# A change to a kernel

A Trainium2 kernel in raw Bass. Each change is traced through the code before it is run; then its result is given, and at the end why.

## The inputs

From the reference program:

~~~python
D_MODEL = 1024
BATCH = 1
SEQ = 1024
DEPTH = 2
DEC_BATCH = 8
DEC_SEQ = 8
PAST_LEN = 1024
PAGE_SIZE = 128
H_A = 4
DH_A = D_MODEL // 8
W_A = H_A * DH_A
CHUNK_A = 64
DH = 64
ROT_DIM = DH // 4
ROPE_THETA = 500000.0
BLK = 128
DIL_WINDOWS = (128, 512, 2048)
DIL_RATES = (1, 4, 16)
N_DIL = 3
H_B = D_MODEL // (2 * DH)
W_B = H_B * DH
H_C = D_MODEL // DH
KV_C = 2
WIN_C = 128
D_FF = 4 * D_MODEL
N_AB = (DEPTH + 1) // 2
N_C = DEPTH // 2
ALPHA = (2.0 * DEPTH) ** 0.25
BETA = (8.0 * DEPTH) ** -0.25
LN_EPS = 1e-5
IN_AB = 4 * W_A + 2 * H_A + 3 * N_DIL * W_B
OUT_AB = W_A + W_B
IN_C = (H_C + 2 * KV_C) * DH
OUT_C = H_C * DH
kernel_name = 'hybrid_mlstm_dilated_swa_decoder_step'
_drawn_inputs = setup_inputs
def setup_inputs(seed: int = 0) -> dict:
    key = jax.random.key(seed)
    ks = jax.random.split(key, 24)
    def nrm(k, shape, scale):
        return jax.random.normal(k, shape, jnp.float32) * scale
    b_gate = jnp.concatenate([nrm(ks[10], (N_AB, H_A), 0.1),
                              jnp.linspace(3.0, 6.0, H_A, dtype=jnp.float32)[None, :] + nrm(ks[11], (N_AB, H_A), 0.1)], axis=-1)
    return {
        'x_prompt': nrm(ks[0], (BATCH, SEQ, D_MODEL), 1.0),
        'x_sample': nrm(ks[1], (DEC_BATCH, DEC_SEQ, D_MODEL), 1.0),
        'state_mlstm_C': nrm(ks[2], (N_AB, DEC_BATCH, H_A, DH_A, DH_A), DH_A ** -0.5),
        'state_mlstm_n': nrm(ks[3], (N_AB, DEC_BATCH, H_A, DH_A), 0.5),
        'state_mlstm_m': nrm(ks[4], (N_AB, DEC_BATCH, H_A), 1.0),
        'cache_dil1_kv': nrm(ks[5], (N_AB, DEC_BATCH, min(DIL_WINDOWS[0], PAST_LEN), 2, H_B, DH), 1.0),
        'cache_dil2_kv': nrm(ks[6], (N_AB, DEC_BATCH, min(DIL_WINDOWS[1], PAST_LEN), 2, H_B, DH), 1.0),
        'cache_dil3_kv': nrm(ks[7], (N_AB, DEC_BATCH, min(DIL_WINDOWS[2], PAST_LEN), 2, H_B, DH), 1.0),
        'cache_swa_kv': nrm(ks[8], (N_C, DEC_BATCH, min(WIN_C, PAST_LEN), 2, KV_C, DH), 1.0),
        'w_in_ab': nrm(ks[9], (N_AB, D_MODEL, IN_AB), D_MODEL ** -0.5),
        'b_gate_ab': b_gate,
        'w_out_ab': nrm(ks[12], (N_AB, OUT_AB, D_MODEL), BETA * OUT_AB ** -0.5),
        'w_in_c': nrm(ks[13], (N_C, D_MODEL, IN_C), D_MODEL ** -0.5),
        'sinks_c': nrm(ks[14], (N_C, H_C), 0.5),
        'w_out_c': nrm(ks[15], (N_C, OUT_C, D_MODEL), BETA * OUT_C ** -0.5),
        'ln1_g': 1.0 + nrm(ks[16], (DEPTH, D_MODEL), 0.05),
        'ln1_b': nrm(ks[17], (DEPTH, D_MODEL), 0.02),
        'ln2_g': 1.0 + nrm(ks[18], (DEPTH, D_MODEL), 0.05),
        'ln2_b': nrm(ks[19], (DEPTH, D_MODEL), 0.02),
        'w_up': nrm(ks[20], (DEPTH, D_MODEL, D_FF), D_MODEL ** -0.5),
        'w_down': nrm(ks[21], (DEPTH, D_FF, D_MODEL), BETA * D_FF ** -0.5),
    }
def setup_inputs(seed=0):
    import zlib
    import numpy as np
    out = dict(_drawn_inputs(seed))
    spreads = {}
    factors = {'sinks_c': 8.0}
    for name, (base, spread) in spreads.items():
        noise = np.random.default_rng([zlib.crc32(name.encode()), seed]).standard_normal(out[name].shape)
        drawn = base * np.exp(spread * noise) if base else spread * noise
        out[name] = __import__('jax').numpy.asarray(drawn.astype(out[name].dtype))
    for name, factor in factors.items():
        out[name] = (out[name] * factor).astype(out[name].dtype)
    return out
~~~

## The kernel

This version passes the check below. Parts that the changes do not touch are left out, as marked.

~~~python
from contextlib import ExitStack
import numpy as np
import concourse.bass as bass
from concourse import mybir
F32 = mybir.dt.float32
F32R = mybir.dt.float32r
ALU = mybir.AluOpType
ACT = mybir.ActivationFunctionType
AX = mybir.AxisListType
P = 128
D = 1024
KT = D // P
SEQ = 1024
NT = SEQ // P
BD, TD = 8, 8
NS = BD * TD
# ... lines 17 to 19 left out
HB, DH = 8, 64
WB = HB * DH
NG = 3
# ... lines 23 to 26 left out
HC, KVC = 16, 2
# ... lines 28 to 35 left out
def constants():
# ... lines 37 to 82 left out
    at, cols = {}, 0
    for name, a in c.items():
        at[name] = (cols, a.shape[1])
# ... lines 86 to 91 left out
    def __init__(self, sem, per=1, credit=0, pre=0):
        self.sem, self.per, self.credit, self.pre = sem, per, credit, pre
    def done(self, n, c=0, back=0):
        return n * self.per + (self.credit + self.pre + c + 1 - back)
def hold(eng):
    eng.nop(nofuse=True)
class Phase:
    def __init__(self, nc, env):
        self.nc, self.env, self.stack, self.given = nc, env, ExitStack(), []
    def enter_context(self, manager):
        self.given.append(self.stack.enter_context(manager))
        return self.given[-1]
    def __enter__(self):
        self.env["sems"] = self
        return self
    def clear_spent(self, sp):
        if self.env["spent"]:
            for s in self.env["spent"].given:
                sp.sem_clear(s)
# ... lines 111 to 115 left out
def own_semaphores(phase):
# ... lines 117 to 134 left out
class Banks:
    def __init__(self, sem, pools, order):
        self.full_sem, self.free_sem, self.at, used = [], [], {}, {}
        for b in range(sum(pools.values())):
            self.full_sem.append(sem(f"full{b}"))
            self.free_sem.append(sem(f"free{b}"))
# ... lines 141 to 143 left out
        turn = dict.fromkeys(pools, 0)
        for key, pool in order:
            b = first[pool] + turn[pool] % pools[pool]
# ... lines 147 to 152 stand in the diff
    def free(self, *key):
        b, before = self.at[key]
        return self.free_sem[b], before + 1
    def empty(self, *key):
        b, before = self.at[key]
        return self.free_sem[b], before
@own_semaphores
def attention(nc, env, name, groups, cfg):
    H, QW, KW, swa = cfg["heads"], cfg["qw"], cfg["kw"], cfg["sinks"] is not None
    CHUNKS, SLOTS = cfg["chunks"], cfg["slots"]
    ZW = sum(w for w, _ in CHUNKS)
    COL = [sum(w for w, _ in CHUNKS[:c]) for c in range(len(CHUNKS))]
    NCH = len(CHUNKS)
# ... lines 166 to 169 left out
    PAIRS = H // 2
# ... lines 171 to 183 left out
    def rows_of(n):
        return P if n % TILES < NT else NS
# ... lines 186 to 221 left out
    with ExitStack() as ctx:
        def sb(nm, shape, dt=F32):
            return ctx.enter_context(nc.sbuf_tensor(f"{name}_{nm}", shape, dt))
        def ps(nm):
            return ctx.enter_context(nc.psum_tensor(f"{name}_{nm}", [P, 512], F32))
        def sem(nm):
            return env["sems"].enter_context(nc.semaphore(f"{name}_{nm}"))
# ... lines 229 to 232 left out
        xT = [[sb(f"xT{i}_{x}", [P, KT, P], F32R) for x in ("hi", "lo")] for i in range(2)]
        w_parts = [sb(f"w_{x}", [P, KT, ZW], F32R) for x in ("hi", "lo")]
# ... lines 235 to 247 left out
        psum = [ps(f"ps_{'aaaabbcc'[b]}{b}") for b in range(8)]
        banks = Banks(sem, {"a": 4, "b": 2, "c": 2}, uses())
        def bank(*key):
            return psum[banks.at[key][0]]
        def staged(g, c):
# ... lines 253 to 255 left out
            at = SLOTS[(g * NCH + c) % len(SLOTS)]
            return cfg["w"][:, :, at:at + CHUNKS[c][0]]
        x_loaded = [sem(f"x_loaded{i}") for i in range(2)]
# ... lines 259 to 281 left out
        with nc.Block() as block:
            @block.sync
            def _(sp):
                def load_x(n):
                    g, i = group(n), n % TILES
                    if i == NT:
                        sp.dma_start(xn[n % 2][0:NS, :], cfg["xs"]).then_inc(x_loaded[n % 2], 16)
                        return
                    parts = row_tiles(cfg["x"], g["rate"], i // 2, i % 2)
                    for dst, src in zip(halves(xn[n % 2][:, :], parts), parts):
                        sp.dma_start(dst, src).then_inc(x_loaded[n % 2], 16)
# ... lines 293 to 319 left out
                env["sems"].clear_spent(sp)
# ... lines 321 to 370 left out
            def _(pe):
                def begin(*key):
                    used, count = banks.empty(*key)
# ... lines 374 to 380 left out
                def x_transposes(n):
# ... lines 382 to 410 left out
                def project(n, c):
                    rows = rows_of(n)
                    if c == 0:
                        for half in range(2):
                            pe.wait_ge(*banks.free(n, "x", half))
                    begin(n, "z", c)
                    cols = slice(COL[c], COL[c] + CHUNKS[c][0])
                    for k in range(KT):
                        if n % TILES == 0 and k % (KT // 2) == 0:
                            pe.wait_ge(*lo_count(n // TILES, c, k // (KT // 2)))
                        hi, lo = (w[:, k, cols] for w in w_parts)
                        if rows == P:
                            passes = [(*xw, P) for xw in split_passes((xT[n % 2][0][:, k, :], hi), (xT[n % 2][1][:, k, :], lo))]
                        else:
                            passes = sample_passes(xT[n % 2][0][:, k, :], hi, lo, k == KT - 1)
                        for q, (xp, wp, w) in enumerate(passes):
                            last = pe.matmul(bank(n, "z", c)[0:w, 0:CHUNKS[c][0]], xp, wp,
                                             start=(k == 0 and q == 0), stop=(k == KT - 1 and q == len(passes) - 1))
                    last.then_inc(banks.full(n, "z", c)[0], 1)
# ... lines 430 to 478 left out
            def _(act):
# ... lines 480 to 482 left out
                def x_out(n):
# ... lines 484 to 672 left out
def mlstm(nc, env, cfg):
    EDGES = cfg["edges"]
    NCH, U = len(EDGES) - 1, 6
# ... lines 676 to 683 left out
    with ExitStack() as ctx:
        def sb(nm, shape, dt=F32):
            return ctx.enter_context(nc.sbuf_tensor(f"m_{nm}", shape, dt))
        def sem(nm):
            return env["sems"].enter_context(nc.semaphore(f"m_{nm}"))
        xn = [sb(f"xn{i}", [P, D]) for i in range(2)]
        xT_hi = [sb(f"xT{i}_hi", [P, KT, P], F32R) for i in range(2)]
        xT_lo = [sb("xT0_lo", [P, KT, P], F32R), cfg["xT_lo"]]
# ... lines 692 to 718 left out
        def sb_late(nm, shape):
            return late.enter_context(nc.sbuf_tensor(f"m_{nm}", shape, F32))
# ... lines 721 to 741 left out
        x_loaded = [sem(f"x_loaded{i}") for i in range(2)]
# ... lines 743 to 755 left out
        loaded, m0_loaded, s_cleared = sem("s_loaded"), sem("s_m0_loaded"), sem("s_cleared")
# ... lines 757 to 762 left out
        def ps(nm):
            return ctx.enter_context(nc.psum_tensor(f"m_{nm}", [P, 512], F32))
# ... lines 765 to 850 left out
                def project(n, par, chunks):
                    for c in chunks:
                        pe.wait_ge(z_free.sem, z_free.done(n, c, back=2))
                        if isinstance(n, int) and n == 0:
                            pe.wait_ge(w_lo, c + 1)
                        for k in range(KT):
                            hi, lo = w_high[c][:, k, :], w_low[c][:, k, :]
                            if isinstance(n, int) and n == NT:
                                passes = sample_passes(xT_hi[par][:, k, :], hi, lo, k == KT - 1)
                            else:
                                passes = [(*xw, P) for xw in split_passes((xT_hi[par][:, k, :], hi), (xT_lo[par][:, k, :], lo))]
                            for q, (xp, wp, rows_out) in enumerate(passes):
                                last = pe.matmul(zbank(par, c)[0:rows_out, 0:W_AT[c]], xp, wp, start=(k == 0 and q == 0),
                                                 stop=(k == KT - 1 and q == len(passes) - 1))
                        last.then_inc(z_full.sem, 1)
# ... lines 866 to 1322 left out
    for half in range(2):
# ... lines 1324 to 1346 left out
def window_sample_and_projection(nc, env, cfg):
# ... lines 1348 to 1352 left out
    NTT = NT + 1
    def rows_of(n):
        return P if n < NT else NS
# ... lines 1356 to 1374 left out
    with ExitStack() as ctx:
        def sb(nm, shape, dt=F32):
            return ctx.enter_context(nc.sbuf_tensor(f"wp_{nm}", shape, dt))
        def ps(nm):
            return ctx.enter_context(nc.psum_tensor(f"wp_{nm}", [P, 512], F32))
        def sem(nm):
            return env["sems"].enter_context(nc.semaphore(f"wp_{nm}"))
        with ExitStack() as overlaid:
            mlp_tiles = mlp_tensors(nc, cfg["mlp_name"], overlaid, (
                "xT0_hi", "xT0_lo", "up_hi", "up_lo", "small", "dn_hi", "dn_lo", "xT1_hi", "xT1_lo", "hT0_hi", "hT0_lo", "h0", "h1", "h2",
                "xT2_hi", "xT2_lo", "hT1_hi", "hT1_lo"))
# ... lines 1386 to 1396 left out
        ob = sb("ob", [P, BD, DH])
        mixt = [sb(f"mixt{i}", [P, D]) for i in (1, 0)][::-1]
        mT = [[sb(f"mT{i}_{x}", [P, KT, P], F32R) for x in ("hi", "lo")] for i in range(2)]
        wo = [sb(f"wo_{x}", [P, KT, D], F32R) for x in ("hi", "lo")]
        y = sb("y", [P, D])
        gb, bb = sb("gb", [P, D]), sb("bb", [P, D])
        t = ln_tiles(sb)
        psum = [ps(f"ps_{'ttyykkss'[b]}{b}") for b in range(8)]
        banks = Banks(sem, {"t": 2, "y": 2, "k": 2, "s": 2}, uses())
# ... lines 1406 to 1414 left out
        x_loaded = [sem(f"x_loaded{i}") for i in range(2)]
# ... lines 1416 to 1419 left out
        acc = cfg["acc"]
        y_ready = sem("y_ready")
        ff = cfg["mlp"](mlp_tiles, psum, [(y_ready, n + 1) for n in range(NTT)], banks.free(NT, "y", 0))
        def ahead(n):
# ... lines 1424 to 1428 left out
        with nc.Block() as block:
            @block.sync
            def _(sp):
                def load_x(n):
                    sp.dma_start(acc[n][0:rows_of(n), :], cfg["x"][n * P:n * P + rows_of(n), :]).then_inc(x_loaded[n % 2], 16)
# ... lines 1434 to 1451 left out
                env["sems"].clear_spent(sp)
# ... lines 1453 to 1475 left out
            def _(pe):
                def begin(*key):
                    used, before = banks.empty(*key)
# ... lines 1479 to 1492 left out
                def project(n):
                    rows = rows_of(n)
                    for half in range(2):
                        pe.wait_ge(*banks.free(n, "m", half))
                    for c in range(2):
                        begin(n, "y", c)
                        for k in range(KT):
                            if k % 4 == 0:
                                pe.wait_ge(w_lo, 2 * c + k // 4 + 1)
                            hi, low = (w[:, k, c * 512:(c + 1) * 512] for w in wo)
                            if rows == P:
                                passes = [(*mw, P) for mw in split_passes((mT[n % 2][0][:, k, :], hi), (mT[n % 2][1][:, k, :], low))]
                            else:
                                passes = sample_passes(mT[n % 2][0][:, k, :], hi, low, k == KT - 1)
                            for q, (mp, wp, w) in enumerate(passes):
                                last = pe.matmul(bank(n, "y", c)[0:w, :], mp, wp, start=(k == 0 and q == 0),
                                                 stop=(k == KT - 1 and q == len(passes) - 1))
                        last.then_inc(banks.full(n, "y", c)[0], 1)
# ... lines 1511 to 1719 left out
@own_semaphores
def sample_and_projection(nc, env, cfg):
    cst = env["cst"]
    ident = cst("ident")
    NB, PAIRS, PR = 9, HB // 2, 32
# ... lines 1725 to 1728 left out
    NTT = NT + 1
    def rows_of(n):
        return P if n < NT else NS
# ... lines 1732 to 1754 left out
    with ExitStack() as ctx:
        def sb(nm, shape, dt=F32):
            return ctx.enter_context(nc.sbuf_tensor(f"sp_{nm}", shape, dt))
        def ps(nm):
# ... lines 1759 to 1764 stand in the diff
            return late[:, c0 - RESIDENT:c0 - RESIDENT + w]
# ... lines 1766 to 1776 stand in the diff
        prob = sb("prob", [P, KEYS])
# ... lines 1778 to 1793 stand in the diff
            return psum[banks.at[key][0]]
        fresh_loaded, late_loaded, gb_loaded, zeroed = sem("fresh_loaded"), sem("late_loaded"), sem("gb_loaded"), sem("zeroed")
        k_loaded = [sem(f"k_loaded{g}") for g in range(NG)]
        v_loaded, x_loaded, m_loaded, og_loaded = sem("v_loaded"), sem("x_loaded"), sem("m_loaded"), sem("og_loaded")
        ob_stored = [sem(f"ob_stored{i}") for i in range(2)]
        stored = [sem(f"stored{i}") for i in range(2)]
        w_hi, w_lo, q_ready, max_ready, e_done, m_hi = (
            sem(nm) for nm in ("w_hi", "w_lo", "q_ready", "max_ready", "e_done", "m_hi"))
        delta_ready, exp_done, products, summed, merged = (sem(nm) for nm in ("delta_ready", "exp_done", "products", "summed", "merged"))
# ... lines 1803 to 1808 stand in the diff
                def cache_rows(n, which):
                    c1, c2, c3 = (c[n].rearrange("s x h d -> s x (h d)") for c in cfg["caches"])
                    c2 = c2.rearrange("(p j) x c -> p j x c", j=4)
                    c3 = c3.rearrange("(p a j) x c -> p a j x c", a=4, j=4)
                    return c1[:, which, :], c2[:, :, which, :], c3[:, 0:2, :, which, :]
                def load_keys(n):
                    c1, c2, c3 = cache_rows(n, 0)
                    sp.dma_start(keys[:, 0, :], c1).then_inc(k_loaded[0], 16)
                    sp.dma_start(keys[:, 1:5, :], c2).then_inc(k_loaded[1], 16)
                    for a in range(2):
                        sp.dma_start(keys[a:P:2, 5:9, :], c3[:, a]).then_inc(k_loaded[2], 16)
# ... lines 1820 to 1827 left out
                def load_x(n):
                    src = cfg["x"][n * P:(n + 1) * P, :] if n < NT else cfg["xs"]
                    sp.dma_start(xt[0:rows_of(n), :], src).then_inc(x_loaded, 16)
                def load_mix(n):
                    if n < NT:
                        sp.dma_start(mixt[:, 0:WA], cfg["mix"][n * P:(n + 1) * P, 0:WA]).then_inc(m_loaded, 16)
                    else:
                        sp.dma_start(mixt[0:NS, :], cfg["mix"][SEQ:SEQ + NS, :]).then_inc(m_loaded, 16)
                def load_groups(n):
                    for g in range(NG):
                        sp.dma_start(og[:, g, :], cfg["og"][g][n * P:(n + 1) * P, :]).then_inc(og_loaded, 16)
                def store_sample(n):
                    sp.wait_ge(*banks.free(n, "o"))
                    out = cfg["mix"][SEQ:SEQ + NS, WA:D].rearrange("(b t) (h d) -> b h t d", t=TD, d=DH)[n]
# ... lines 1842 to 1847 stand in the diff
                sp.dma_start(fresh, cfg["zs"][:, 0:2 * NG * WB]).then_inc(fresh_loaded, 16)
                load_keys(0)
                load_groups(0)
# ... lines 1851 to 1854 left out
                sp.dma_start(gb[:, :], cfg["g"].to_broadcast([P, D])).then_inc(gb_loaded, 16)
                sp.dma_start(bb[:, :], cfg["b"].to_broadcast([P, D])).then_inc(gb_loaded, 16)
                sp.wait_ge(*banks.full(0, "k", NB - 1))
# ... lines 1858 to 1860 left out
                env["sems"].clear_spent(sp)
                for n in range(NTT + 2):
# ... lines 1863 to 1877 left out
                    if n + 2 < BD:
                        sp.wait_ge(*banks.full(n + 1, "k", NB - 1))
# ... lines 1880 to 1882 left out
                        load_mix(n + 1)
                    if n + 1 < BD:
                        sp.wait_ge(*banks.full(n, "o"))
# ... lines 1886 to 1897 stand in the diff
                    used, before = banks.empty(*key)
                    if before:
                        pe.wait_ge(used, before)
                    for dst, src in zip(outs, ins):
                        last = pe.transpose(dst, src, ident[0:src.shape[0], 0:src.shape[0]])
                    last.then_inc(banks.full(*key)[0], 1)
                def key_transposes(n):
                    for i in range(NB):
# ... lines 1906 to 1910 left out
                def scores(n):
# ... lines 1912 to 1914 left out
                    for i, g in enumerate((1, 2, 0)):
                        used, before = banks.empty(n, "s", i)
                        if before:
                            pe.wait_ge(used, before)
# ... lines 1919 to 1923 left out
                            last.then_inc(banks.full(n, "s", i)[0], 1)
                    for g in range(NG):
                        for u in range(PAIRS):
# ... lines 1927 to 1937 stand in the diff
                            pe.wait_ge(used, before)
                        for k in range(KT):
                            hi, low = (w[:, k, c * 512:(c + 1) * 512] for w in wo)
                            if rows == P:
                                passes = [(*mw, P) for mw in split_passes((mT[0][:, k, :], hi), (mT[1][:, k, :], low))]
                            else:
                                passes = sample_passes(mT[0][:, k, :], hi, low, k == KT - 1)
                            for q, (mp, wp, w) in enumerate(passes):
                                last = pe.matmul(bank(n, "y", c)[0:w, :], mp, wp, start=(k == 0 and q == 0),
                                                 stop=(k == KT - 1 and q == len(passes) - 1))
                        last.then_inc(banks.full(n, "y", c)[0], 1)
# ... lines 1949 to 1957 left out
                def mix_transposes(n):
                    rows = rows_of(n)
                    pe.wait_ge(m_loaded, 16 * (n + 1))
                    if n < NT:
                        pe.wait_ge(merged, n + 1)
# ... lines 1963 to 1966 left out
                def weighted(n):
# ... lines 1968 to 1976 left out
                    for g in range(NG):
                        for u in range(PAIRS):
                            last = pe.matmul(out[u * PR:(u + 1) * PR, 0:P], pTn[:, g, u * PR:(u + 1) * PR],
                                             vnew[:, g, u * P:(u + 1) * P], start=False, stop=(g == NG - 1))
                    last.then_inc(banks.full(n, "o")[0], 1)
                pe.wait_ge(fresh_loaded, 16)
                for i in range(3):
                    transposes([bank("q", i)[:, j * NS:(j + 1) * NS] for j in range(8)],
                               [fresh[:, (8 * i + j) * P:(8 * i + j + 1) * P] for j in range(8)], "q", i)
                key_transposes(0)
                for n in range(NTT + 1):
# ... lines 1988 to 1994 stand in the diff
                        prob_transposes(n)
                    if n < NTT:
# ... lines 1997 to 2002 stand in the diff
            def prob_out(copy, eng, n, j):
                eng.wait_ge(*banks.full(n, "p", j))
                if j < 2:
# ... lines 2006 to 2008 left out
                copy(pTn[:, :, :].rearrange("p g r -> p (g r)"), bank(n, "p", j)[0:TD, P:(1 + NG) * P]).then_inc(banks.free(n, "p", j)[0], 1)
            @block.scalar
            def _(act):
# ... lines 2012 to 2021 left out
                for c in range(2):
                    cs = slice(c * 512, (c + 1) * 512)
                    nc.scalar.copy(wo[0][:, :, cs], cfg["w"][:, :, cs]).then_inc(w_hi, 1)
# ... lines 2025 to 2031 left out
                for n in range(NTT + 2):
# ... lines 2033 to 2036 left out
                    if n >= 2:
                        root(nc, act, t, rows_of(n - 2), ln_ready, log_done, rstd_ready, n - 2)
                    if n + 1 < BD:
                        for i in range(0, NB, 2):
                            key_out(nc.scalar.copy, act, n + 1, i)
                    if n < BD:
                        prob_out(nc.scalar.copy, act, n, 0)
# ... lines 2044 to 2049 stand in the diff
            def _(pool):
                pool.memset(qblk[:, :, :], 0.0).then_inc(zeroed, 1)
                for n in range(NT):
                    if n < NT:
# ... lines 2054 to 2056 left out
                        pool.tensor_tensor(mixt[:, WA:D], mixt[:, WA:D], part[0][:, :], ALU.add).then_inc(merged, 1)
            @block.vector
            def _(dve):
# ... lines 2060 to 2111 left out
                def mix_rest(n):
                    rows = rows_of(n)
                    for half in range(2):
# ... lines 2115 to 2117 left out
                        dve.tensor_tensor(dst, bank(n, "m", half)[:, :].rearrange("p (k t) -> p k t", t=P)[:, :, 0:rows],
                                          mT[0][:, ks, 0:rows].bitcast(F32), ALU.subtract).then_inc(banks.free(n, "m", half)[0], 1)
                def residual(n, c):
                    rows, cs = rows_of(n), slice(c * 512, (c + 1) * 512)
                    dve.wait_ge(x_loaded, 16 * (n + 1))
# ... lines 2123 to 2134 left out
                for c in range(2):
                    cs = slice(c * 512, (c + 1) * 512)
                    dve.wait_ge(w_hi, c + 1)
                    dve.tensor_tensor(wo[1][:, :, cs], cfg["w"][:, :, cs], wo[0][:, :, cs].bitcast(F32), ALU.subtract).then_inc(w_lo, 1)
# ... lines 2139 to 2145 left out
                for n in range(NTT + 2):
# ... lines 2147 to 2150 left out
                    if n >= 2:
                        for c in range(2):
                            dve.wait_ge(*banks.free(n - 2, "y", c))
                        statistics(dve, link, t, rows_of(n - 2), y[0:rows_of(n - 2), :], ln_ready)
                    if n < NT:
                        merge(n)
                    if n >= 2:
                        if n >= 4:
                            dve.wait_ge(stored[n % 2], 16 * ((n - 2) // 2))
                        if n == 2:
                            dve.wait_ge(gb_loaded, 32)
# ... lines 2162 to 2167 stand in the diff
                        key_outs(n + 1, (1, 3))
                    if 1 <= n <= NTT:
                        residual(n - 1, 1)
                    if n + 1 < BD:
                        key_outs(n + 1, (5, 7))
                    if n < BD:
# ... lines 2174 to 2183 stand in the diff
EARLY = 4
TOK_CHUNKS = [(0, 384), (384, 384), (768, 320)]
FG = 256
NFG = FF // FG
FT = FG // P
X_AHEAD = 4
def mlp_tensors(nc, name, sb_of, order):
    shapes = {"acc8": ([P, D], F32), "eps": ([P, 1], F32)}
    for x in ("hi", "lo"):
        shapes[f"up_{x}"], shapes[f"dn_{x}"] = ([P, KT, FG], F32R), ([P, FT, D], F32R)
        for c, (_, w) in enumerate(TOK_CHUNKS):
            shapes[f"xT{c}_{x}"] = ([P, KT, w], F32R)
        for i in range(2):
            shapes[f"hT{i}_{x}"] = ([P, FT, NPAD if x == "hi" else SEQ], F32R)
    for i in range(3):
        shapes[f"h{i}"] = ([P, 384], F32)
    for i in range(2):
        for x in ("mean32", "mean", "var", "ve", "r", "a"):
            shapes[f"{x}{i}"] = ([P, 1], F32)
    small = [f"{x}{i}" for i in range(2) for x in ("mean32", "mean", "var", "ve", "r", "a")] + ["eps"]
    return {nm: sb_of.enter_context(nc.sbuf_tensor(f"{name}_{nm}", *shapes[nm]))
            for key in order for nm in (small if key == "small" else [key])}
def mlp(nc, env, name, cfg, tiles):
    cst = env["cst"]
    ident = cst("ident")
    NTT = NT + 1
    UP, DN = FT * len(TOK_CHUNKS), 2 * NTT
    up_v = cfg["w_up"].rearrange("(k p) (j n) -> j p k n", p=P, n=FG)
    dn_v = cfg["w_down"].rearrange("(j f p) n -> j p f n", p=P, f=FT)
    def sem(nm):
        return env["sems"].enter_context(nc.semaphore(f"{name}_{nm}"))
    up_flat, dn_flat_raw = cfg["up_raw"], cfg["dn_raw"]
    up_raw, dn_raw = up_flat.rearrange("p (k n) -> p k n", n=FG), dn_flat_raw.rearrange("p (f n) -> p f n", f=FT)
    up, dn = ([tiles[f"{w}_{x}"] for x in ("hi", "lo")] for w in ("up", "dn"))
    xT = [[tiles[f"xT{c}_{x}"] for x in ("hi", "lo")] for c in range(len(TOK_CHUNKS))]
    acc = cfg["acc"] + ([tiles["acc8"][:, :]] if len(cfg["acc"]) == NT else [])
    hT = [[tiles[f"hT{i}_{x}"] for x in ("hi", "lo")] for i in range(2)]
# ... lines 2221 to 2223 left out
    gb, bb = up_flat[:, 0:D], up_flat[:, D:2 * D]
    t = [{x: tiles[f"{x}{i}"] for x in ("mean32", "mean", "var", "ve", "r", "a")} for i in range(2)]
    eps = tiles["eps"]
    spare = xT[0][0][:, :, :].rearrange("p k t -> p (k t)")[:, 0:D]
    ps_u, ps_d = cfg["psum"][0:4], cfg["psum"][4:8]
    ahead = cfg["ahead"]
# ... lines 2230 to 2235 stand in the diff
    gb_loaded, step, cleared = sem("gb_loaded"), sem("step"), sem("cleared")
    t_full, t_free, x_split = sem("t_full"), sem("t_free"), sem("x_split")
    up_hi, up_lo, dn_hi, dn_lo = (Count(sem(x)) for x in ("up_hi", "up_lo", "dn_hi", "dn_lo"))
    u_full, relu_done, squared = Count(sem("u_full"), UP), Count(sem("relu_done"), UP, credit=3), Count(sem("squared"), UP)
# ... lines 2240 to 2243 left out
    def rows_of(n):
        return P if n < NT else NS
# ... lines 2246 to 2253 left out
    def x_transposes(pe, n):
        rows = rows_of(n)
        pe.wait_ge(*x_ready[n])
        for half in range(2):
# ... lines 2258 to 2263 left out
    def x_out(act, n):
        for half in range(2):
# ... lines 2266 to 2268 left out
    def x_rest(dve, n):
        for half in range(2):
# ... lines 2271 to 2273 left out
    def split_weights(act, n, raw, hi, loaded, used, ready):
        act.wait_ge(loaded, 16 * (n + 1))
        if used is not None:
            act.wait_ge(*used)
        nc.scalar.copy(hi[:, :, :].rearrange("p k n -> p (k n)"), raw[:, :, :].rearrange("p k n -> p (k n)"))\
            .then_inc(ready.sem, 1)
    def rest(dve, n, raw, parts, hi, lo):
        dve.wait_ge(hi.sem, hi.done(n))
        dve.tensor_tensor(parts[1][:, :, :], raw[:, :, :], as32(parts[0][:, :, :]), ALU.subtract).then_inc(lo.sem, 1)
    def first_up_high(act):
        split_weights(act, 0, up_raw, up[0], up_loaded, None, up_hi)
    def first_up_low(dve):
        rest(dve, 0, up_raw, up, up_hi, up_lo)
    def emit(block):
        @block.sync
        def _(sp):
            def load_up(n):
# ... lines 2291 to 2300 stand in the diff
                sp.wait_ge(dn_lo.sem, dn_lo.done(i))
                load_dn(i + 1)
            sp.wait_ge(up_lo.sem, up_lo.done(NFG - 2))
            load_up(NFG - 1)
            sp.wait_ge(up_lo.sem, up_lo.done(NFG - 1))
            sp.dma_start(last_dn_raw.rearrange("p (f n) -> p f n", f=FT), dn_v[NFG - 1]).then_inc(last_loaded, 16)
            sp.wait_ge(last_lo, 1)
            sp.dma_start(gb, cfg["g"].to_broadcast([P, D])).then_inc(gb_loaded, 16)
            sp.dma_start(bb, cfg["b"].to_broadcast([P, D])).then_inc(gb_loaded, 16)
            for i, m in enumerate(ORDER):
                sp.wait_ge(out_ready.sem, out_ready.done(i))
                sp.dma_start(cfg["out"](m), acc[m][0:rows_of(m), :]).then_inc(stored[i // 5], 16)
                if i == 6:
                    sp.wait_ge(stored[0], 16 * 5)
                    cfg["prefetch"](sp)
            if cfg["ends"]:
                sp.wait_ge(stored[0], 16 * 5)
                sp.wait_ge(stored[1], 16 * 4)
        @block.tensor
        def _(pe):
            def hidden_unit(n, b):
                f, (t0, w) = unit(b)
                pe.wait_ge(relu_done.sem, relu_done.done(n, b, back=3))
# ... lines 2324 to 2329 left out
            def hidden(n):
                pe.wait_ge(up_lo.sem, up_lo.done(n))
                for b in range(UP):
                    hidden_unit(n, b)
            def down_part(n, par, b, weights, starts, stops):
                m, c = ORDER[b // 2], b % 2
                bank = ps_d[(n % 2 * DN + b) % 4 if isinstance(n, int) else (par * DN + b) % 4]
                for f in range(FT):
                    hi, lo = (w[:, f * D + c * 512:f * D + (c + 1) * 512] for w in weights)
# ... lines 2339 to 2387 left out
        def _(act):
# ... lines 2389 to 2447 left out
            for i, m in enumerate(ORDER):
                moments(i, t[i % 2], rows_of(m), acc[m][0:rows_of(m), :])
        @block.gpsimd
        def _(pool):
            pool.sem_inc(relu_done.sem, 3)
            pool.sem_inc(d_free.sem, 4)
            pool.sem_inc(h_lo.sem, 3)
            pool.memset(acc[NT][NS:2 * NS, :], 0.0).then_inc(cleared, 1)
            pool.wait_ge(cleared, 1)
            pool.wait_ge(relu_done.sem, relu_done.done(0, 0))
            pool.memset(eps[:, :], EPS).then_inc(cleared, 1)
            with pool.Fori(0, NFG // 2) as i:
                for par in range(2):
                    n = 2 * i + par
                    for b in range(UP):
                        w = unit(b)[1][1]
                        hs = h[(par * UP + b) % 3][:, 0:w]
                        pool.wait_ge(relu_done.sem, relu_done.done(n, b))
                        pool.tensor_tensor(hs, hs, hs, ALU.mult).then_inc(squared.sem, 1)
        @block.vector
        def _(dve):
# ... lines 2469 to 2506 left out
            def finish(i):
# ... lines 2508 to 2518 left out
                dve.scalar_tensor_tensor(out=y, in0=y, scalar=r, in1=bb[0:rows, :], op0=ALU.mult, op1=ALU.add).then_inc(out_ready.sem, 1)
# ... lines 2520 to 2543 left out
            for i, m in enumerate(ORDER):
# ... lines 2545 to 2547 left out
                    fold_sample()
                if i == 1:
                    dve.wait_ge(gb_loaded, 32)
# ... lines 2551 to 2557 stand in the diff
            return nc.dram_tensor(nm, shape, F32, kind="Internal").ap()
        def sem(nm):
            return ctx.enter_context(nc.semaphore(nm))
        consts = ctx.enter_context(nc.sbuf_tensor("consts", [P, RESIDENT], F32))
        front = ctx.enter_context(ExitStack())
        m_edges = (0, 3 * P, 6 * P, 10 * P, 13 * P, 4 * WA + 2 * HA)
        with ExitStack() as early:
            m_raw = [early.enter_context(nc.sbuf_tensor(f"m_w{c}_raw", [P, KT, m_edges[c + 1] - m_edges[c]], F32)) for c in (3, 4)]
# ... lines 2566 to 2568 left out
        w_group = front.enter_context(nc.sbuf_tensor("w_group", [P, KT, 2 * WB], F32))
# ... lines 2570 to 2580 left out
        env = {"cst": cst, "const": a["const"], "sems": ctx, "const_loaded": const_loaded, "spent": None}
        w_sems = {}
        def load_chunk(eng, dst, c, name, ranges, src):
            if name not in w_sems:
                w_sems[name] = [sem(f"w_{name}{i}") for i in range(len(ranges))]
            c0, width = ranges[c]
            eng.dma_start(dst, src.rearrange("(k p) n -> p k n", p=P)[:, :, c0:c0 + width]).then_inc(w_sems[name][c], 16)
# ... lines 2588 to 2635 left out
        def prefetch_wo0(sp):
            sp.dma_start(w_group[:, :, :], a["w_out_ab"][0].rearrange("(k p) n -> p k n", p=P)).then_inc(wo_sem0, 16)
        attention(nc, env, "g", [dilated(g) for g in range(NG)], dict(
            heads=HB, qw=WB, kw=WB, sinks=None, x=xp, xs=xs, w=w_group, w_sems=[w_sems[f"g{g}"] for g in range(NG)], out_norm=False,
            chunks=[(WB, [("qk", 0, WB)]), (WB, [("qk", WB, WB)]), (WB, [("v", 0, WB)])], slots=[0, 512], x_given=(), prefetch=prefetch_wo0,
            load_chunk=lambda sp, g, c, dst: load_chunk(sp, dst, c, f"g{g}", group_ranges(g), w_in)))
        x_mid = [dram(f"x_mid{i}", (SEQ + NS, D)) for i in range(2)]
# ... lines 2643 to 2649 stand in the diff
                    .then_inc(f_sems[layer][0], 16)
                sp.dma_start(dn_raw.rearrange("p (f n) -> p f n", f=FT), a["w_down"][layer].rearrange("(j f p) n -> j p f n", p=P, f=FT)[0])\
                    .then_inc(f_sems[layer][1], 16)
            return run
        def feed_forward(layer, tiles, **more):
            if layer == 0:
                def out(n):
                    return x_mid[1][n * P:n * P + (P if n < NT else NS), :]
            else:
                def out(n):
                    return o[0][0, n * P:(n + 1) * P, :] if n < NT else o[1].rearrange("b t d -> (b t) d")
            return mlp(nc, env, f"f{layer}", dict(x=x_mid[0], w_up=a["w_up"][layer], w_down=a["w_down"][layer], out=out,
                                          g=a["ln2_g"][layer:layer + 1, :], b=a["ln2_b"][layer:layer + 1, :], ends=layer == 1,
                                          up_loaded=f_sems[layer][0], dn_loaded=f_sems[layer][1], stored=f_sems[layer][2:], **more), tiles)
        def windowed():
# ... lines 2665 to 2677 left out
            attention(nc, env, "c", [dict(
                rate=1, mask="m_swa", rope=a["rope"][0], out=mix_c[0:SEQ, :], kv_tiles="last",
                kv_rows=lambda i, par, which: [out_p[:, which, :]], spread=spread, store_sample=store_sample, copy_sample=copy_sample)],
                dict(heads=HC, qw=HC * DH, kw=KVC * DH, sinks=a["sinks_c"][0:1, :], x=x_mid[1][0:SEQ, :],
                     xs=x_mid[1][SEQ:SEQ + NS, :], w_sems=[w_sems["c"]], out_norm=True, x_given=[w_group[:, n, :] for n in range(2)],
                     chunks=[(2 * KVC * DH, [("qk", HC * DH, KVC * DH), ("v", 0, KVC * DH)]), (512, [("qk", 0, 512)]), (512, [("qk", 512, 512)])],
                     slots=c_slots, prefetch=None, x_stored=[(f_sems[0][2], 16 * 5), (f_sems[0][3], 16 * 4)],
                     load_chunk=lambda sp, g, c, dst: load_chunk(sp, dst, c, "c", c_ranges, a["w_in_c"][0])))
        c_ranges = [(HC * DH, 2 * KVC * DH), (0, 512), (512, 512)]
        w_sems["c"] = [sem(f"w_c{c}") for c in range(len(c_ranges))]
        c_slots = [w_group[:, 2:4, :].rearrange("p a n -> p (a n)").rearrange("p (k n) -> p k n", k=KT),
                   w_group[:, 4:8, :].rearrange("p a n -> p (a n)").rearrange("p (k n) -> p k n", k=KT)]
        key_stack = ExitStack()
# ... lines 2691 to 2713 stand in the diff
        with nc.sbuf_tensor("acc", [P, NT + 1, D], F32) as acc_t, nc.sbuf_tensor("wo1", [P, 6 * D], F32) as wo:
            acc = [acc_t[:, n, :] for n in range(NT + 1)]
            up_raw, dn_raw = wo[:, 0:2 * D], wo[:, 2 * D:4 * D]
            window_sample_and_projection(nc, env, dict(
                cache=a["cache_swa_kv"][0], zs=zs_c, sinks=a["sinks_c"][0:1, :], w=wo, wo=a["w_out_c"][0], x=x_mid[1], mix=mix_c,
                acc=acc, prefetch=prefetch_mlp(1, up_raw, dn_raw), g=a["ln1_g"][1:2, :], b=a["ln1_b"][1:2, :], mlp_name="f1",
                mlp=lambda tiles, psum, x_ready, bank2_free: feed_forward(
                    1, tiles, acc=acc, up_raw=up_raw, dn_raw=dn_raw, psum=psum, ahead=X_AHEAD, x_ready=x_ready, bank2_free=bank2_free,
                    prefetch=lambda sp: None)))
        with nc.Block() as block:
            @block.sync
            def _(sp):
                sp.wait_ge(copied, 16 * ((NG + 1) * BD + 2 * NG + 1))
# ... lines 2727 to 2746 left out
~~~

## The check

Each version is built for the chip and then run in the instruction-level simulator with its race detector on. The run must end, and the outputs must be finite and agree with the reference within bounds. A version can fail by a data race, a semaphore race, a deadlock, NaN or inf, wrong values, a read of memory that it has not written, or a refusal by the build. The simulator fills memory that was never written with NaN and refuses most reads of bytes that still belong to an earlier tile.

## Change 1, to the kernel above

~~~diff
--- before.py
+++ after.py
@@ -147,6 +147,9 @@
             turn[pool] += 1
             self.at[key] = (b, used.get(b, 0))
             used[b] = used.get(b, 0) + 1
+        self.used = used
+    def drained(self, b):
+        return self.free_sem[b], self.used[b]
     def full(self, *key):
         b, before = self.at[key]
         return self.full_sem[b], before + 1
@@ -1759,6 +1762,10 @@
             return ctx.enter_context(nc.psum_tensor(f"sp_{nm}", [P, 512], F32))
         def sem(nm):
             return env["sems"].enter_context(nc.semaphore(f"sp_{nm}"))
+        with ExitStack() as overlaid:
+            mlp_tiles = mlp_tensors(nc, cfg["mlp_name"], overlaid, (
+                "xT0_hi", "xT0_lo", "up_hi", "up_lo", "small", "dn_hi", "dn_lo", "xT1_hi", "xT1_lo", "hT0_hi", "hT0_lo", "h0", "h1", "h2",
+                "xT2_hi", "xT2_lo", "acc8", "hT1_hi", "hT1_lo"))
         late = sb("late", [P, CONST.shape[1] - RESIDENT])
         def late_cst(nm):
             c0, w = CONST_AT[nm]
@@ -1766,11 +1773,8 @@
         keys = cfg["keys"]
         after_split = cfg["w"].rearrange("p k n -> p (k n)")
         values = after_split[:, 0:NB * WB].rearrange("p (b c) -> p b c", c=WB)
-        gb, bb = after_split[:, NB * WB:NB * WB + D], after_split[:, NB * WB + D:NB * WB + 2 * D]
-        vnew = after_split[0:TD, NB * WB + 2 * D:].rearrange("t (g c) -> t g c", c=WB)
-        io = sb("io", [P, 4, D])
-        xt, y, yn = io[:, 0, :], io[:, 1, :], [io[:, 2, :], io[:, 3, :]]
-        fresh = io[0:NS, 0:3, :].rearrange("t a c -> t (a c)")
+        vnew = after_split[0:TD, NB * WB:NB * WB + NG * WB].rearrange("t (g c) -> t g c", c=WB)
+        gb, bb = after_split[:, 6 * D:7 * D], after_split[:, 7 * D:8 * D]
         qkT = sb("qkT", [P, 2, NG * PAIRS, NS])
         qblk = sb("qblk", [P, NG * PAIRS, PR])
         kT = sb("kT", [P, NB, PAIRS, P])
@@ -1778,16 +1782,19 @@
         mx, nmx, den, rden, pick = (sb(nm, [P, w]) for nm, w in (("mx", 4), ("nmx", 1), ("den", 1), ("rden", 1), ("pick", 2)))
         pT = sb("pT", [P, NB, P])
         pTn = sb("pTn", [TD, NG, P])
-        oh = sb("oh", [P, DH])
-        ob = [sb(f"ob{i}", [P, DH]) for i in range(2)]
-        wo = [sb(f"wo_{x}", [P, KT, D], F32R) for x in ("hi", "lo")]
-        mixt = sb("mixt", [P, D])
-        mT = [sb(f"mT_{x}", [P, KT, P], F32R) for x in ("hi", "lo")]
         og = sb("og", [P, NG, SROW])
         top, dl, ed, tot, rt, cw = (sb(nm, shape) for nm, shape in (("top", [P, HB]), ("dl", [P, NG, HB]), ("ed", [P, NG, HB]),
                                                                      ("tot", [P, HB]), ("rt", [P, HB]), ("cw", [P, NG, HB])))
         part = [sb(f"part{i}", [P, WB]) for i in range(2)]
+        oh = sb("oh", [P, DH])
+        ob = [sb(f"ob{i}", [P, DH]) for i in range(2)]
+        mixt = sb("mixt", [P, D])
+        mT = [sb(f"mT_{x}", [P, KT, P], F32R) for x in ("hi", "lo")]
+        wo = [sb(f"wo_{x}", [P, KT, D], F32R) for x in ("hi", "lo")]
         t = ln_tiles(sb)
+        io = sb("io", [P, 4, D])
+        xt, y, yn = io[:, 0, :], io[:, 1, :], [io[:, 2, :], io[:, 3, :]]
+        fresh = io[0:NS, 0:3, :].rearrange("t a c -> t (a c)")
         psum = [ps(f"ps_{'sssyyttt'[b]}{b}") for b in range(8)]
         banks = Banks(sem, {"s": 3, "y": 2, "t": 3}, uses())
         def bank(*key):
@@ -1803,6 +1810,10 @@
         ln_ready, log_done, rstd_ready, normed, out_ready = (
             Count(sem(nm)) for nm in ("ln_ready", "log_done", "rstd_ready", "normed", "out_ready"))
         step = sem("step")
+        m_banks = [banks.at[NT, "m", half][0] for half in range(2)]
+        y_bank = banks.at[NT, "y", 0][0]
+        idle_banks = [0, 1, 2] + [b for b in (5, 6, 7) if b not in m_banks]
+        ff = cfg["mlp"](mlp_tiles, [psum[b] for b in (*m_banks, y_bank, banks.at[NT, "y", 1][0], *idle_banks)], banks.free(NT, "y", 0))
         with nc.Block() as block:
             @block.sync
             def _(sp):
@@ -1842,6 +1853,9 @@
                     for h in range(HB):
                         r0 = h // 2 * PR + h % 2 * TD
                         sp.dma_start(out[h], ob[n % 2][r0:r0 + TD, :]).then_inc(ob_stored[n % 2], 16)
+                def load_ahead(m):
+                    sp.wait_ge(stored[m % 2], 16 * (m // 2 + 1))
+                    ff["load_x"](sp, m)
                 def store(n):
                     sp.wait_ge(out_ready.sem, out_ready.done(n))
                     sp.dma_start(cfg["out"][n * P:n * P + rows_of(n), :], yn[n % 2][0:rows_of(n), :]).then_inc(stored[n % 2], 16)
@@ -1886,12 +1900,15 @@
                         load_values(n + 1)
                     if n == BD:
                         sp.wait_ge(*banks.full(BD - 1, "o"))
-                        cfg["prefetch"](sp)
-                        for m in range(4):
-                            sp.wait_ge(stored[m % 2], 16 * (m // 2 + 1))
-                            cfg["load_ahead"](sp, m)
-                for par in range(2):
-                    sp.wait_ge(stored[par], 16 * len(range(par, NTT, 2)))
+                        for m in range(X_AHEAD):
+                            load_ahead(m)
+                            if m == 1:
+                                cfg["prefetch"](sp)
+                    if n == NTT:
+                        for m in range(X_AHEAD, 6):
+                            load_ahead(m)
+                for m in range(6, NTT):
+                    load_ahead(m)
             @block.tensor
             def _(pe):
                 def transposes(outs, ins, *key):
@@ -1927,11 +1944,13 @@
                             last = pe.matmul(bank(n, "s", 2)[u * PR:(u + 1) * PR, P + g * TD:P + (g + 1) * TD], qblk[:, g * PAIRS + u, :],
                                              qkT[:, 1, g * PAIRS + u, n * TD:(n + 1) * TD], start=True, stop=True)
                     last.then_inc(banks.full(n, "s", 2)[0], 1)
-                def project(n):
+                def project(n, between=None):
                     rows = rows_of(n)
                     for half in range(2):
                         pe.wait_ge(*banks.free(n, "m", half))
                     for c in range(2):
+                        if c == 1 and between is not None:
+                            ff["x_transposes"](pe, between)
                         pe.wait_ge(w_lo, c + 1)
                         used, before = banks.empty(n, "y", c)
                         if before:
@@ -1988,7 +2007,7 @@
                     if n < BD:
                         scores(n)
                     if n >= 1:
-                        project(n - 1)
+                        project(n - 1, between=2 if n == NTT else None)
                     if n + 1 < BD:
                         key_transposes(n + 1)
                     if n < BD:
@@ -1997,6 +2016,12 @@
                         mix_transposes(n)
                     if n < BD:
                         weighted(n)
+                    if n == NT:
+                        for b in idle_banks:
+                            pe.wait_ge(*banks.drained(b))
+                        for m in range(2):
+                            ff["x_transposes"](pe, m)
+                ff["x_transposes"](pe, 3)
             def key_out(copy, eng, n, i):
                 eng.wait_ge(*banks.full(n, "k", i))
                 copy(kT[:, i, :, :].rearrange("p u t -> p (u t)"), bank(n, "k", i)[:, :]).then_inc(banks.free(n, "k", i)[0], 1)
@@ -2044,6 +2069,16 @@
                         prob_out(nc.scalar.copy, act, n, 2)
                     if n < NTT:
                         mix_out(n)
+                    if n == NT:
+                        act.wait_ge(*banks.free(BD - 1, "o"))
+                        act.wait_ge(merged, NT)
+                        for m in range(2):
+                            ff["x_out"](act, m)
+                    if n == NTT:
+                        ff["x_out"](act, 2)
+                        ff["first_up_high"](act)
+                    if n == NTT + 1:
+                        ff["x_out"](act, 3)
                     if n + 1 < NT:
                         group_weights(n + 1)
             @block.gpsimd
@@ -2162,6 +2197,9 @@
                         o = yn[n % 2][0:rows_of(n - 2), :]
                         centre_and_gain(dve, t, rows_of(n - 2), y[0:rows_of(n - 2), :], o, gb).then_inc(normed.sem, 1)
                         scale_and_shift(dve, link, t, rows_of(n - 2), rstd_ready, n - 2, o, bb).then_inc(out_ready.sem, 1)
+                    if n == NTT:
+                        ff["x_rest"](dve, 2)
+                        ff["first_up_low"](dve)
                     if 1 <= n <= NTT:
                         residual(n - 1, 0)
                     if n + 1 < BD:
@@ -2174,10 +2212,16 @@
                         prob_out(dve.tensor_copy, dve, n, 1)
                     if n < NTT:
                         mix_rest(n)
+                    if n == NT:
+                        for m in range(2):
+                            ff["x_rest"](dve, m)
+                    if n == NTT:
+                        ff["x_rest"](dve, 3)
                     if n + 1 < NT:
                         deltas(n + 1)
                     if n < BD:
                         finish(n)
+            ff["emit"](block)
 NTOK = SEQ + NS
 NPAD = (NT + 1) * P
 ORDER = (0, 1, NT) + tuple(range(2, NT))
@@ -2230,6 +2274,8 @@
     x_later = ((4, 5), (6,), (7,), (8,), (), ()) if ahead else ((4,), (5,), (6,), (7, 8), (), ())
     x_loaded = [sem(f"x_loaded{i}") for i in range(len(cfg["x_ready"]), NTT)]
     x_ready = cfg["x_ready"] + [(s, 16) for s in x_loaded]
+    def load_x(sp, n):
+        sp.dma_start(acc[n][0:rows_of(n), :], cfg["x"][n * P:n * P + rows_of(n), :]).then_inc(x_loaded[n], 16)
     stored = cfg["stored"]
     up_loaded, dn_loaded = cfg["up_loaded"], cfg["dn_loaded"]
     last_loaded, last_hi, last_lo = sem("last_loaded"), sem("last_hi"), sem("last_lo")
@@ -2291,10 +2337,6 @@
                 sp.dma_start(up_raw[:, :, :], up_v[n]).then_inc(up_loaded, 16)
             def load_dn(n):
                 sp.dma_start(dn_raw[:, :, :], dn_v[n]).then_inc(dn_loaded, 16)
-            for n, loaded in zip(range(NTT - len(x_loaded), NTT), x_loaded):
-                sp.dma_start(acc[n][0:rows_of(n), :], cfg["x"][n * P:n * P + rows_of(n), :]).then_inc(loaded, 16)
-            if not ahead:
-                env["sems"].clear_spent(sp)
             with sp.Fori(0, NFG - 2) as i:
                 sp.wait_ge(up_lo.sem, up_lo.done(i))
                 load_up(i + 1)
@@ -2551,7 +2593,7 @@
                 if i >= 1:
                     finish(i - 1)
             finish(NTT - 1)
-    return dict(x_transposes=x_transposes, x_out=x_out, x_rest=x_rest, first_up_high=first_up_high, first_up_low=first_up_low, emit=emit)
+    return dict(load_x=load_x, x_transposes=x_transposes, x_out=x_out, x_rest=x_rest, first_up_high=first_up_high, first_up_low=first_up_low, emit=emit)
 def program(nc, a, o):
     with ExitStack() as ctx:
         def dram(nm, shape):
@@ -2643,7 +2685,6 @@
         zs_c = dram("zs_c", (NS, (HC + 2 * KVC) * DH))
         mix_c = dram("mix_c", (SEQ + NS, D))
         f_sems = [[sem(f"f{layer}_{nm}") for nm in ("up_loaded", "dn_loaded", "stored_a", "stored_b")] for layer in range(2)]
-        f0_x = [sem(f"f0_x_loaded{n}") for n in range(4)]
         def prefetch_mlp(layer, up_raw, dn_raw):
             def run(sp):
                 sp.dma_start(up_raw.rearrange("p (k n) -> p k n", n=FG), a["w_up"][layer].rearrange("(k p) (j n) -> j p k n", p=P, n=FG)[0])\
@@ -2691,23 +2732,12 @@
         keys = key_stack.enter_context(nc.sbuf_tensor("sample_keys", [P, 9, WB], F32))
         up_raw, dn_raw = (keys[:, 4 * i:4 * i + 4, :].rearrange("p b c -> p (b c)") for i in range(2))
         sample_and_projection(nc, env, dict(
-            keys=keys, prefetch=prefetch_mlp(0, up_raw, dn_raw),
-            load_ahead=lambda sp, n: sp.dma_start(w_group[:, n, :], x_mid[0][n * P:(n + 1) * P, :]).then_inc(f0_x[n], 16),
+            keys=keys, prefetch=prefetch_mlp(0, up_raw, dn_raw), mlp_name="f0",
+            mlp=lambda tiles, psum, bank2_free: feed_forward(
+                0, tiles, acc=[w_group[:, n, :] for n in range(NT)], up_raw=up_raw, dn_raw=dn_raw, psum=psum, ahead=X_AHEAD, x_ready=[],
+                bank2_free=bank2_free, prefetch=lambda sp: load_chunk(sp, c_slots[0], 0, "c", c_ranges, a["w_in_c"][0])),
             caches=[a[f"cache_dil{g + 1}_kv"][0] for g in range(NG)], zs=zs, mix=mix, og=og, w=w_group, w_sem=wo_sem0, x=xp, xs=xs,
             out=x_mid[0], g=a["ln1_g"][0:1, :], b=a["ln1_b"][0:1, :]))
-        @own_semaphores
-        def first_mlp(nc, env):
-            with ExitStack() as tiles_of:
-                tiles = mlp_tensors(nc, "f0", tiles_of, (
-                    "up_hi", "up_lo", "dn_hi", "dn_lo", "xT0_hi", "xT0_lo", "xT1_hi", "xT1_lo", "xT2_hi", "xT2_lo", "acc8",
-                    "hT0_hi", "hT0_lo", "hT1_hi", "hT1_lo", "h0", "h1", "h2", "small"))
-                psum = [tiles_of.enter_context(nc.psum_tensor(f"f0_ps_{'uuuudddd'[b]}{b % 4}", [P, 512], F32)) for b in range(8)]
-                ff = feed_forward(0, tiles, acc=[w_group[:, n, :] for n in range(NT)], up_raw=up_raw, dn_raw=dn_raw, psum=psum, ahead=0,
-                                  x_ready=[(s, 16) for s in f0_x],
-                                  prefetch=lambda sp: load_chunk(sp, c_slots[0], 0, "c", c_ranges, a["w_in_c"][0]))
-                with nc.Block() as block:
-                    ff["emit"](block)
-        first_mlp(nc, env)
         key_stack.close()
         windowed()
         front.close()
~~~

### Trace

1. Hunks in order.
 - `Banks` keeps `used` and gains `drained(b)`, which gives the free semaphore and the total uses of a bank.
 - `sample_and_projection` allocates the f0 MLP tiles in `overlaid`, closes it, then allocates its own tiles over the same bytes.
 - `vnew`, `gb` and `bb` move inside `w_group`. `oh`, `ob`, `mixt`, `mT`, `wo` and `io` move later in the SBUF order.
 - `ff` is made with a permutation of the eight PSUM banks.
 - SP: `load_ahead(m)` loads the stored rows into `acc[m]`; the final wait on `stored` becomes loads 6 to 8.
 - PE: transposes of MLP tiles 0, 1 at n=8, tile 2 inside `project(8)`, tile 3 after the loop.
 - ACT and DVE: matching `x_out`, `x_rest` and the first up split.
 - `ff["emit"](block)` now emits into the same block.
 - `mlp`: `load_x` is added, the loads and the `clear_spent` in its SP code go.
 - `program`: `first_mlp` and its block are removed, as is `f0_x`.

2. `w_group` views, in columns of [P, 8192]. `values` takes 0 to 4608, `vnew` 4608 to 6144, `gb` 6144 to 7168, `bb` 7168 to 8192. No overlap, and all fit. As `acc` tiles, `acc[0..3]` lie in `values`, `acc[4]` straddles `values` and `vnew`, `acc[5]` ends at 6144, and `acc[6]`, `acc[7]` are `gb`, `bb`. Loads 0 to 3 follow `sp.wait_ge(*banks.full(BD - 1, "o"))`, which the last `weighted` matmul signals after its reads of the values and `vnew`. Loads 4 and 5 follow at n=9. That part is ordered.

3. Could load 6 overwrite `gb` while tile 8 still needs it? It comes after SP's whole loop `range(NTT + 2)`. The line placing `store(n)` in that loop is left out; if tile 8 is stored inside it, `out_ready.done(8)` has passed before load 6. DVE reads `gb` for tile 8 at n=10. Undecided by printed lines, and no finding rests on it.

4. Semaphore indices. With `x_ready=[]`, `x_loaded` has nine entries and `x_loaded[n]` is valid for 0 to 8. Layer 1 passes nine `x_ready`, so its list is empty and it never uses `load_x`. `load_ahead(m)` waits for `16 * (m // 2 + 1)`: m=0 gives `stored[0]`≥16, m=7 gives `stored[1]`≥64, m=8 gives `stored[0]`≥80, which equals five even tiles. Each `stored` semaphore has its next store held back in the printed DVE wait on `stored[n % 2]`, so counts do not mix. These close.

5. Layout of the overlay, offsets in bytes per partition from the common base. xT0 pair 2×12288 reaches 24576; up pair 2×8192 reaches 40960; `small` is 13 [P,1] tiles, 52 bytes unpadded, 41012; dn pair 57396; xT1 pair 81972; hT0_hi (2×1152×4=9216) 91188; hT0_lo 99380; three h tiles 103988; xT2 pair (2×10240) 124468; `acc8` 124468 to 128564; then hT1. Padding of the small tiles could shift this by a few hundred bytes.

6. Layout of the phase's own tiles, with L bytes for `late` (width left out). qkT 6144, qblk 1536, kT 18432 reach L+26112. `prob` holds about nine blocks of 128 plus 24 fresh keys, near 4.7 KB; five small statistics, pT 4608, pTn 1536, og about 6.3 KB, weights 384, part 4096 reach about L+47.8 KB (decimal). Then oh, ob, mixt 4096, mT 8192 reach about L+60.9 KB; `wo` is 65536 and reaches about L+126.4 KB; the layer-norm tiles and `io` 16384 follow.

7. What lies under `acc8`? For it to miss `wo`, `t` and `io` altogether, L would have to be about 67 KB or more, or the block would have to end below 124468. The second is impossible, as `io` ends near L+142.8 KB. With L at 67 KB the phase would need about 210 KB, plus 32768 for `w_group` and 18432 for `keys`, beyond the 208 KiB usable. So `acc8` lies on the tail of `wo[1]` (which starts near L+93.6 KB), or, for L under about 2 KB, partly on `t` and `io`. For any plausible L it covers bytes in use until the last projection or layer norm.

8. Who writes `acc8`, and after which wait? One writer is SP's `load_ahead(8)`, after `stored[0]`≥80, when the projection and norm of tile 8 are finished. That one is safe. The second is in the MLP's GpSimd code, printed in full:
`pool.sem_inc(relu_done.sem, 3)`, two more `sem_inc`, then
`pool.memset(acc[NT][NS:2 * NS, :], 0.0).then_inc(cleared, 1)`.
No wait precedes the memset; the wait on `relu_done` comes after it and guards only `eps`.

9. When does Pool reach it? Previously `first_mlp` had its own block with `acc8` allocated in a later scope. Now Pool runs `for n in range(NT)`, whose last instruction adds `part` into `mixt` and increments `merged` to 8, and goes straight to `emit`. Follow tile 7: PE's `mix_transposes(7)` waits on `merged` ≥ 8, then `project(7)` runs in PE's n=8 trip and `project(8)` in n=9. Both read `hi, low = (w[:, k, c * 512:(c + 1) * 512] for w in wo)`; for k=7 the low part is the last 4096 bytes of `wo[1]`, all 128 partitions. So the reads come after the increment that Pool itself made just before the memset, and nothing makes Pool wait for them.

10. Might something else order them? Pool's earlier waits concern `part`, not the projections of tiles 7 and 8, which depend on Pool's own output. The Trainium skill's overview states that the engines run in parallel and meet only through semaphores. The memset writes partitions 64 to 127 of `acc8`, so zeros replace low weights (or norm inputs) for the last tiles. Layer 1 escapes because its `acc` has nine tiles from `acc_t`, and so `acc8` is not among its overlaid tiles.

11. Remaining overlays. xT0 and up (0 to 40960) lie on attention tiles; ACT waits on `banks.free(BD - 1, "o")` and `merged` ≥ 8 first, and DVE's rest waits on ACT's split by the helper's left-out lines. xT1 at 57396 to 81972 lies on `mT` and `wo[0]`; tile 3 is transposed only after `project(8)`, and matmuls complete in order on PE. `eps` waits on the first ReLU. `drained(b)` waits for the total frees before PE reuses idle banks.

12. Weighing. Neither the space nor the new operands give a visible refusal. The unordered Pool memset over `wo[1]` exists on every schedule, since no semaphore path joins it to the later PE reads. A race detector should report it before wrong values are compared. Forecast: a data race in SBUF between that memset and the projection's reads.

Verdict before the run: it fails with a data race (chance of passing: 5 in 100).

### Result

The version read memory that it had not written, or went out of bounds.

~~~text
RuntimeError: Attempt to read data for sbuf tensor sp_wo_lo (id: 183) accessed memory that's potentially conflicting with
  - f0_acc8 (line 2248, 
~~~

## Trying a fix

Steps 8 to 10 found this: `sp_wo_lo` is the low half of `wo`, and `f0_acc8` (line 2248, the allocation in `mlp_tensors`) is the tile zeroed by Pool's unguarded memset. Waiting on `x_ready[NT]` also covers the norm and store of tile 8, should `t` or `io` be overlaid.

~~~diff
--- before.py
+++ after.py
@@ -2495,4 +2495,5 @@
             pool.sem_inc(d_free.sem, 4)
             pool.sem_inc(h_lo.sem, 3)
+            pool.wait_ge(*x_ready[NT])
             pool.memset(acc[NT][NS:2 * NS, :], 0.0).then_inc(cleared, 1)
             pool.wait_ge(cleared, 1)
~~~

Load 8 is issued after `stored[0]` reaches 80, so its count of 16 follows the last projection, norm and store. Pool's three credits are still given first, and that load needs nothing from Pool's later code, so no cycle shows. Layer 1 now waits for `y_ready` at 9, before tile 8 is used. The remaining risk is a second overlay fault, or a left-out wait on `cleared` that comes before tile 8 is ready. Chance of passing: 77 in 100.

The patched version deadlocked.

~~~text
DeadlockException: Deadlock detected!
simulate(): machine quiescent with 48 timeline(s) still parked — deadlock:
  core 0 I-10480: parked on SemWait { wait: SyncWait { sync_type: semaphore, id: 163, ant_name: Some("sp_ln_ready"), wait_mode: sem_ge_imm, wait_value: Some(9), wait_reg: None }, receive_overhead_ns: 8 }
  core 0 I-10482: parked on DeviceAcquire { device: Engine { engine: Activation, component: WAIT_STAGE }, role: OTHER, parts: DeviceParts { mask: 65535, mode: 0 } }
  core 0 I-10484: parked on DeviceAcquire { device: Engine { engine: Activation, component: WAIT_STAGE }, role: OTHER, parts: DeviceParts { mask: 65535, mode: 0 } }
  core 0 I-10486: parked on DeviceAcquire { device: Engine { engine: Activation, component: WAIT_STAGE }, role: OTHER, parts: DeviceParts { mask: 65535, mode: 0 } }
[cut]
~~~

### A second try, on top of the first

The `sp_wo_lo` conflict is gone and a cycle that it hid now shows. ACT is parked on `sp_ln_ready` at 9, which is `ln_ready.done(8)`: `root` for tile 8 at n=10. DVE signals it in `statistics` at n=10. Before that, at n=9, the change has DVE call `x_rest` for MLP tile 3, which likely waits for `x_out` of that tile, since it subtracts the high part. ACT calls `x_out` for tile 3 only at n=10, after `root`. Each engine thus waits for the other; the Pool wait of the first try is only held up by this. The other pairs, tiles 0 and 1 at n=8 and tile 2 at n=9, match. Moving `x_rest` for tile 3 to `NTT + 1` puts both after tile 8's norm and keeps the order of MLP tiles.

~~~diff
--- before.py
+++ after.py
@@ -2216,5 +2216,5 @@
                         for m in range(2):
                             ff["x_rest"](dve, m)
-                    if n == NTT:
+                    if n == NTT + 1:
                         ff["x_rest"](dve, 3)
                     if n + 1 < NT:
~~~

DVE now reaches `statistics` for tile 8 without needing tile 3, so ACT passes `root` and then runs `x_out` for tile 3, and DVE follows. SP can store tile 8 and issue load 8, which releases Pool's memset. No count changes, and `xT1_lo` is written later than before, so no overlay gets tighter. The risk left is another fault in the overlaid tiles that neither run reached, or a left-out wait that closes a further cycle. Chance of passing: 82 in 100.

The patched version passed the check.

The runs confirm that both faults are gone in the simulator; the patched version was not run on a chip. It cures both. The first hunk alone deadlocked; the second was not run alone. That `x_rest` waits for `x_out` rests on left-out lines. The second try says that the move "puts both after tile 8's norm"; that holds for `x_rest` only. ACT's `x_out` for tile 3 comes after `root` for tile 8, and no printed line puts it after DVE's last norm instructions. Pool now also waits for tile 8's norm, store and reload, and `x_rest` for tile 3 no longer precedes that norm. Two other places are `pool.wait_ge(relu_done.sem, relu_done.done(0, 0))` moved above the memset for the first fault, which follows the last projection but not all of tile 8's norm, and ACT's `x_out` for tile 3 moved to `NTT` for the second.

## Why change 1 failed

The rule of the first fault is the check's own: most reads of bytes that another tile has taken are refused. Before the change, `first_mlp` had its own block and allocated its tiles after the projection phase, so Pool could not reach the memset while `wo` was being read. On a chip engines meet only through semaphores, so zeros could replace low weights in partitions 64 to 127.

The second fault follows from program order. An engine that waits cannot reach the increments that stand later in its own code, so two engines that each wait for a later increment of the other stop for good. Before the change the MLP's code followed in a block of its own, so its splits could not be interleaved with `root` and `statistics`.

The trace in hindsight. Steps 8 to 10 reached the right access; step 12 chose the wrong class: "A race detector should report it before wrong values are compared". The check states that most reads of bytes held by another tile are refused, and the overlap is between two differently named tensors, so that class was there to choose.

Step 7's "tail of `wo[1]`" was not established: with L unprinted, any L below about 35 KB puts some of `acc8` on `wo[1]`, not always on its tail, and a larger L puts it on `wo[0]`. The message settles that `wo[1]` is hit. Step 11 likewise places xT1 on `mT` and `wo[0]` without knowing L.

Step 11 passed over the order of ACT and DVE for tile 3, whose `x_rest` stood one trip before its `x_out`. The deadlock of the first try bears this out, and the patched version moves `x_rest` to `NTT + 1`. Comparing the trip numbers of each `x_out` and `x_rest` pair in the diff would have shown it.

To carry over. When a later phase's tiles are overlaid on a live phase and its code is emitted into the same block, check that every write that takes bytes of the live phase, memsets included, is ordered after the last use of those bytes, by a wait, a chain of waits or an explicit drain. An unordered overlay of two named tensors may be refused as a foreign-tile read rather than reported as a race. When paired steps of two engines are woven into another loop, look for a consumer that waits in an earlier trip than its producer's; it deadlocks if the producer's engine must first wait for something that stands later in the consumer's own code.
